# A ninth expert-row ring slot, paid for by aliasing work buffers onto shared areas and dropping the separate MLA mask

A Trainium2 kernel in raw Bass, reviewed for correctness before it was run.

## The reference

~~~python
import math
import jax, jax.numpy as jnp
from jax import lax
import numpy as np
D_MODEL = 1024
BATCH = 1
SEQ = 512
DEPTH = 2
DIFF_HEADS = 4
DIFF_HD = 64
DIFF_W = DIFF_HEADS * 2 * DIFF_HD
MLA_HEADS = 8
MLA_NOPE = 64
MLA_ROPE = 32
MLA_V = 64
MLA_QK = MLA_NOPE + MLA_ROPE
Q_LORA = 256
KV_LORA = 128
MLA_W = MLA_HEADS * MLA_V
ROPE_THETA = 10000.0
CONV_W = 512
CONV_K = 3
N_BRANCH = 3
PEER_HEADS = 8
N_KEYS = 128
N_EXPERTS = N_KEYS * N_KEYS
PEER_DQ = 256
PEER_DK = PEER_DQ // 2
K_SUB = 16
PEER_TOPK = 16
PEER_CHUNK = 128
PLE_DIM = 256
BLOCK_Q = 128
NORM_EPS = 1e-6
NEG_INF = -1e30
IN_SPLITS = (DIFF_W, DIFF_W, DIFF_W, Q_LORA, KV_LORA, MLA_ROPE, CONV_W, CONV_W, CONV_W, N_BRANCH * D_MODEL)
D_IN = 3 * DIFF_W + Q_LORA + KV_LORA + MLA_ROPE + 3 * CONV_W + N_BRANCH * D_MODEL
kernel_name = "hybrid_diffattn_mla_shortconv_peer"
def _rms(x, g):
    xf = x.astype(jnp.float32)
    y = xf * lax.rsqrt(jnp.mean(xf * xf, axis=-1, keepdims=True) + NORM_EPS)
    return (y * g.astype(jnp.float32)).astype(x.dtype)
def _alibi_slopes(n):
    return 2.0 ** (-8.0 * jnp.arange(1, n + 1, dtype=jnp.float32) / n)
def _rope(x, pos):
    half = MLA_ROPE // 2
    freqs = ROPE_THETA ** (-jnp.arange(half, dtype=jnp.float32) / half)
    ang = pos.astype(jnp.float32)[:, None] * freqs[None, :]
    cos, sin = jnp.cos(ang), jnp.sin(ang)
    x1 = x[..., :half].astype(jnp.float32)
    x2 = x[..., half:].astype(jnp.float32)
    out = jnp.concatenate([x1 * cos - x2 * sin, x2 * cos + x1 * sin], axis=-1)
    return out.astype(x.dtype)
def _causal_probs(qb, k, start, scale, slopes):
    nq, nk = qb.shape[-2], k.shape[-2]
    s = jnp.einsum('bhmqd,bhmkd->bhmqk', qb, k).astype(jnp.float32) * scale
    dist = (start + jnp.arange(nq))[:, None] - jnp.arange(nk)[None, :]
    if slopes is not None:
        s = s - slopes[None, :, None, None, None] * jnp.abs(dist).astype(jnp.float32)
    s = jnp.where(dist >= 0, s, NEG_INF)
    return jax.nn.softmax(s, axis=-1)
def _sweep_blocks(block_fn, seq):
    out = lax.map(block_fn, jnp.arange(seq // BLOCK_Q))
    out = jnp.moveaxis(out, 0, 2)
    return out.reshape(out.shape[0], out.shape[1], seq, out.shape[-1])
def _diff_attention(q_raw, k_raw, v_raw, g_q, g_k, lq1, lk1, lq2, lk2, g_sub, lambda_init):
    B, S, _ = q_raw.shape
    q = _rms(q_raw.reshape(B, S, DIFF_HEADS, 2, DIFF_HD), g_q).transpose(0, 2, 3, 1, 4)
    k = _rms(k_raw.reshape(B, S, DIFF_HEADS, 2, DIFF_HD), g_k).transpose(0, 2, 3, 1, 4)
    v = v_raw.reshape(B, S, DIFF_HEADS, 2 * DIFF_HD).transpose(0, 2, 1, 3)
    lam = (jnp.exp(jnp.sum(lq1.astype(jnp.float32) * lk1.astype(jnp.float32)))
           - jnp.exp(jnp.sum(lq2.astype(jnp.float32) * lk2.astype(jnp.float32)))
           + lambda_init)
    slopes = _alibi_slopes(DIFF_HEADS)
    scale = DIFF_HD ** -0.5
    def block(i):
        start = i * BLOCK_Q
        qb = lax.dynamic_slice_in_dim(q, start, BLOCK_Q, axis=3)
        p = _causal_probs(qb, k, start, scale, slopes)
        a = p[:, :, 0] - lam * p[:, :, 1]
        return jnp.einsum('bhqk,bhkd->bhqd', a.astype(v.dtype), v)
    o = _sweep_blocks(block, S)
    o = _rms(o, g_sub) * (1.0 - lambda_init)
    return o.transpose(0, 2, 1, 3).reshape(B, S, DIFF_W)
def _mla(c_q, c_kv, k_rope, g_cq, w_uq, g_ckv, w_ukv, g_q, g_k):
    B, S, _ = c_q.shape
    pos = jnp.arange(S)
    q = (_rms(c_q, g_cq) @ w_uq).reshape(B, S, MLA_HEADS, MLA_QK)
    kv = (_rms(c_kv, g_ckv) @ w_ukv).reshape(B, S, MLA_HEADS, MLA_NOPE + MLA_V)
    k_nope, v = kv[..., :MLA_NOPE], kv[..., MLA_NOPE:]
    k = jnp.concatenate([k_nope, jnp.broadcast_to(k_rope[:, :, None, :], (B, S, MLA_HEADS, MLA_ROPE))], axis=-1)
    q = _rms(q, g_q).transpose(0, 2, 1, 3)
    k = _rms(k, g_k).transpose(0, 2, 1, 3)
    q = jnp.concatenate([q[..., :MLA_NOPE], _rope(q[..., MLA_NOPE:], pos)], axis=-1)[:, :, None]
    k = jnp.concatenate([k[..., :MLA_NOPE], _rope(k[..., MLA_NOPE:], pos)], axis=-1)[:, :, None]
    v = v.transpose(0, 2, 1, 3)
    scale = MLA_QK ** -0.5
    def block(i):
        start = i * BLOCK_Q
        qb = lax.dynamic_slice_in_dim(q, start, BLOCK_Q, axis=3)
        p = _causal_probs(qb, k, start, scale, None)[:, :, 0]
        return jnp.einsum('bhqk,bhkd->bhqd', p.astype(v.dtype), v)
    o = _sweep_blocks(block, S)
    return o.transpose(0, 2, 1, 3).reshape(B, S, MLA_W)
def _short_conv(b_gate, c_gate, xv, conv_w):
    u = c_gate * xv
    S = u.shape[1]
    up = jnp.pad(u, ((0, 0), (CONV_K - 1, 0), (0, 0)))
    y = conv_w[0] * up[:, 0:S]
    for j in range(1, CONV_K):
        y = y + conv_w[j] * up[:, j:j + S]
    return b_gate * y
def _peer(h, w_query, sub_keys, u_tab, v_tab):
    B, S, D = h.shape
    ht = h.reshape(-1, PEER_CHUNK, D)
    def chunk(hc):
        T = hc.shape[0]
        q = (hc @ w_query).reshape(T, PEER_HEADS, 2, PEER_DK)
        s = jnp.einsum('thpd,phnd->thpn', q, sub_keys).astype(jnp.float32)
        top_s, top_i = lax.top_k(s, K_SUB)
        cand = (top_s[:, :, 0, :, None] + top_s[:, :, 1, None, :]).reshape(T, PEER_HEADS, K_SUB * K_SUB)
        best_s, best_c = lax.top_k(cand, PEER_TOPK)
        i1 = jnp.take_along_axis(top_i[:, :, 0], best_c // K_SUB, axis=-1)
        i2 = jnp.take_along_axis(top_i[:, :, 1], best_c % K_SUB, axis=-1)
        expert = i1 * N_KEYS + i2
        gate = jax.nn.softmax(best_s, axis=-1)
        u_sel = u_tab[expert]
        act = jax.nn.gelu(jnp.einsum('thkd,td->thk', u_sel, hc), approximate=False)
        w = (gate * act.astype(jnp.float32)).astype(hc.dtype)
        return jnp.einsum('thk,thkd->td', w, v_tab[expert])
    return lax.map(chunk, ht).reshape(B, S, D)
def _layer(x, p_i, layer_idx, g_mix, w_in, g_diff_q, g_diff_k, lam_q1, lam_k1, lam_q2, lam_k2,
           g_diff_sub, g_cq, w_uq, g_ckv, w_ukv, g_mla_q, g_mla_k, conv_w, w_br_diff, w_br_mla,
           w_br_conv, w_out, g_ffn, w_query, sub_keys, u_experts, v_experts, g_ple, w_ple_gate,
           w_ple_proj):
    B, S, D = x.shape
    lambda_init = 0.8 - 0.6 * math.exp(-0.3 * layer_idx)
    h = _rms(x, g_mix)
    z = h @ w_in
    offsets = np.cumsum(IN_SPLITS)[:-1].tolist()
    dq, dk, dv, cq, ckv, kr, cb, cc, cx, gates = jnp.split(z, offsets, axis=-1)
    y_d = _diff_attention(dq, dk, dv, g_diff_q, g_diff_k, lam_q1, lam_k1, lam_q2, lam_k2, g_diff_sub, lambda_init)
    y_m = _mla(cq, ckv, kr, g_cq, w_uq, g_ckv, w_ukv, g_mla_q, g_mla_k)
    y_c = _short_conv(cb, cc, cx, conv_w)
    g = jax.nn.sigmoid(gates).reshape(B, S, N_BRANCH, D)
    mixed = g[:, :, 0] * (y_d @ w_br_diff) + g[:, :, 1] * (y_m @ w_br_mla) + g[:, :, 2] * (y_c @ w_br_conv)
    x = x + mixed @ w_out
    x = x + _peer(_rms(x, g_ffn), w_query, sub_keys, u_experts, v_experts)
    x = x + jax.nn.sigmoid(_rms(x, g_ple) @ w_ple_gate) * (p_i @ w_ple_proj)
    return x
def setup_inputs(seed: int = 0) -> dict:
    key = jax.random.key(seed)
    ks = jax.random.split(key, 30)
    L, D = DEPTH, D_MODEL
    def nrm(k, shape, scale):
        return jax.random.normal(k, shape, jnp.float32) * scale
    def gain(k, shape):
        return 1.0 + 0.05 * jax.random.normal(k, shape, jnp.float32)
    return {
        "x": nrm(ks[0], (BATCH, SEQ, D), 1.0),
        "p": nrm(ks[1], (DEPTH, BATCH, SEQ, PLE_DIM), 1.0),
        "g_mix": gain(ks[2], (L, D)),
        "w_in": nrm(ks[3], (L, D, D_IN), D ** -0.5),
        "g_diff_q": gain(ks[4], (L, DIFF_HD)),
        "g_diff_k": gain(ks[5], (L, DIFF_HD)),
        "lam_q1": nrm(ks[6], (L, DIFF_HD), 0.1),
        "lam_k1": nrm(ks[7], (L, DIFF_HD), 0.1),
        "lam_q2": nrm(ks[8], (L, DIFF_HD), 0.1),
        "lam_k2": nrm(ks[9], (L, DIFF_HD), 0.1),
        "g_diff_sub": gain(ks[10], (L, 2 * DIFF_HD)),
        "g_cq": gain(ks[11], (L, Q_LORA)),
        "w_uq": nrm(ks[12], (L, Q_LORA, MLA_HEADS * MLA_QK), Q_LORA ** -0.5),
        "g_ckv": gain(ks[13], (L, KV_LORA)),
        "w_ukv": nrm(ks[14], (L, KV_LORA, MLA_HEADS * (MLA_NOPE + MLA_V)), KV_LORA ** -0.5),
        "g_mla_q": gain(ks[15], (L, MLA_QK)),
        "g_mla_k": gain(ks[16], (L, MLA_QK)),
        "conv_w": nrm(ks[17], (L, CONV_K, CONV_W), CONV_K ** -0.5),
        "w_br_diff": nrm(ks[18], (L, DIFF_W, D), DIFF_W ** -0.5),
        "w_br_mla": nrm(ks[19], (L, MLA_W, D), MLA_W ** -0.5),
        "w_br_conv": nrm(ks[20], (L, CONV_W, D), CONV_W ** -0.5),
        "w_out": nrm(ks[21], (L, D, D), D ** -0.5),
        "g_ffn": gain(ks[22], (L, D)),
        "w_query": nrm(ks[23], (L, D, PEER_HEADS * PEER_DQ), D ** -0.5),
        "sub_keys": nrm(ks[24], (L, 2, PEER_HEADS, N_KEYS, PEER_DK), PEER_DK ** -0.5),
        "u_experts": nrm(ks[25], (L, N_EXPERTS, D), D ** -0.5),
        "v_experts": nrm(ks[26], (L, N_EXPERTS, D), PEER_HEADS ** -0.5),
        "g_ple": gain(ks[27], (L, D)),
        "w_ple_gate": nrm(ks[28], (L, D, D), D ** -0.5),
        "w_ple_proj": nrm(ks[29], (L, PLE_DIM, D), PLE_DIM ** -0.5),
    }
def reference(x, p, g_mix, w_in, g_diff_q, g_diff_k, lam_q1, lam_k1, lam_q2, lam_k2, g_diff_sub,
              g_cq, w_uq, g_ckv, w_ukv, g_mla_q, g_mla_k, conv_w, w_br_diff, w_br_mla, w_br_conv,
              w_out, g_ffn, w_query, sub_keys, u_experts, v_experts, g_ple, w_ple_gate, w_ple_proj):
    for i in range(DEPTH):
        x = _layer(x, p[i], i, g_mix[i], w_in[i], g_diff_q[i], g_diff_k[i], lam_q1[i], lam_k1[i],
                   lam_q2[i], lam_k2[i], g_diff_sub[i], g_cq[i], w_uq[i], g_ckv[i], w_ukv[i],
                   g_mla_q[i], g_mla_k[i], conv_w[i], w_br_diff[i], w_br_mla[i], w_br_conv[i],
                   w_out[i], g_ffn[i], w_query[i], sub_keys[i], u_experts[i], v_experts[i],
                   g_ple[i], w_ple_gate[i], w_ple_proj[i])
    return x
_drawn_inputs = setup_inputs
def setup_inputs(seed=0):
    import zlib
    import numpy as np
    out = dict(_drawn_inputs(seed))
    spreads = {}
    factors = {'g_cq': 3.529,
     'g_ckv': 2.713,
     'g_mla_q': 3.8,
     'g_mla_k': 3.265,
     'g_ple': 3.558,
     'lam_q2': 3.579}
    for name, (base, spread) in spreads.items():
        noise = np.random.default_rng([zlib.crc32(name.encode()), seed]).standard_normal(out[name].shape)
        drawn = base * np.exp(spread * noise) if base else spread * noise
        out[name] = __import__('jax').numpy.asarray(drawn.astype(out[name].dtype))
    for name, factor in factors.items():
        out[name] = (out[name] * factor).astype(out[name].dtype)
    return out
~~~

## The kernel before

This version passed the check below.

Parts that the change does not touch are left out, as marked.

~~~python
from contextlib import ExitStack
import numpy as np
import concourse.bass as bass
from concourse import mybir
F32 = mybir.dt.float32
U32 = mybir.dt.uint32
ALU = mybir.AluOpType
ACT = mybir.ActivationFunctionType
AX = mybir.AxisListType.X
P = 128
D = 1024
SEQ = 512
DEPTH = 2
KT = D // P
HALF = 256
STEPS = DEPTH * SEQ // HALF
EPS = 1e-6
MASKED = -1e30
LOWEST = -3e38
HIGHEST = 3e38
DH, DHD = 4, 64
MH, MQK, MNOPE, MROPE, MV = 8, 96, 64, 32, 64
QL, KVL = 256, 128
LATENT = QL + KVL + MROPE
HEADS, TOPK = 8, 16
HP = 2 * HEADS
ROWS = HEADS * TOPK
CANDS = 4 * TOPK + (TOPK - 4) * 4
LAMBDA_INIT = [0.8 - 0.6 * float(np.exp(-0.3 * layer)) for layer in range(DEPTH)]
SLOPES = [2.0 ** (-8.0 * (h + 1) / DH) for h in range(DH)]
RING = 8
STEP_ROWS = 2 * ROWS
DIAGS = 4
COLS = ["g_mix", "g_ple", "g_ffn", "g_dq", "g_dk", "g_dsub", "g_cq", "g_ckv", "g_mq", "g_mk", "conv"]
COL_N = dict(g_mix=KT, g_ple=KT, g_ffn=KT, g_dq=1, g_dk=1, g_dsub=1, g_cq=2, g_ckv=1, g_mq=1, g_mk=1, conv=12)
COL_AT, NCOL = {}, 0
for _name in COLS:
    COL_AT[_name] = NCOL
    NCOL += COL_N[_name]
W_SLOTS = 3
PLE_TILES = [2048, 2048, 1024] * 2
MIX_TILES = [2048, 2048, 2048] * 6
DENSE_TILES = ([2048] * 6 + [2048] * 6 + [4 * LATENT] * 2 + [1536, 1024] + MIX_TILES + [2048] * 4
               + [2048] * HEADS)
NT_PLE, NT_DENSE = len(PLE_TILES), len(DENSE_TILES)
COUNTS = {
# ... lines 47 to 57 left out
TOPK_OPS = [3, 16, 16, 16, 4, 4, 4]
# ... lines 59 to 63 left out
ROWS_IN = {
# ... lines 65 to 71 left out
PE_PART = {"ple_out": 0, "conv_c": 0, "conv_x": 0, "conv_b": 0, "qkv": 0, "latent": 0, "gate_a": 0, "gate_b": 0, "branch_first": 0, "branch_more": 0,
           "out": 0, "query": 0.5, "scores": 0.5, "rank": 0.5, "topk": 1, "taps": 1, "diff_sq": 1, "diff_norm": 1,
           "ple_norm": 1, "x_norm": 1, "ffn_norm": 1, "ple_rstd": 0.5, "ffn_rstd": 0.5, "rows": 0.5, "tail_norm": 0.5, "tail_out": 0.5}
MOST = 2 / 3
TICKS = {"ple_out": 6, "conv_c": 2, "conv_x": 2, "conv_b": 2, "qkv": 4, "latent": 4, "gate_a": 2, "gate_b": 2, "branch_first": 2, "branch_more": 2,
         "out": 4, "query": 2, "tail_out": 3}
ROWS_FIRST = ("ple_norm", "tail_norm", "x_norm", "ffn_norm", "taps", "diff_sq", "diff_norm", "diff_flip", "diff_sub", "mla_norm", "mla_sums",
              "mla_qk", "mla_rope", "mix_turn", "rank", "topk")
TOPK_ROWS, END_ROWS = 2, 7
ROWS_LAST = ("diff_scores", "diff_pv", "mla_scores", "mla_flip", "mla_pv")
class At:
    def __init__(self, base, tiles):
        self.evacs, self.act, self.taken, self.dve = base
        self.tile = tiles
def tiles_done(name, at, pairs):
# ... lines 87 to 113 left out
MIX_EARLY, MIX_LATE = [], [(0, 0), (0, 1), (0, 2), (1, 0), (1, 1), (1, 2)]
MIX_SHARED = [(n, br) for n, br in MIX_EARLY + MIX_LATE if br != 1]
# ... lines 116 to 191 left out
TILES_OF = {"ple_out": 3, "qkv": 2, "latent": 2, "conv_c": 1, "conv_x": 1, "conv_b": 1, "mla_up": 2,
            "gate_b": 2, "branch_first": 1, "branch_more": 1, "out": 2, "query": 1}
def timeline():
    base, tile, plan, where, done, pairs = [0, 0, 0, 0], 0, [], {}, [], 0
    for step in range(-1, STEPS + 1):
# ... lines 197 to 200 left out
        for st in stages:
            at = At(tuple(base), tile)
            where[st] = at
            base = [a + b for a, b in zip(base, counts(st))]
            tiles = TILES_OF.get(st[0], 0) if st[0] != "mla_up" or st[2] else 0
            if tiles:
# ... lines 207 to 211 left out
            if with_rows:
                units = int(STEP_ROWS * spent / whole + 1e-9) - served
                if served < ROWS < served + units:
                    units = ROWS - served
                served += units
            row.append((st, at, units))
        plan.append((step, row, STEP_ROWS - served if with_rows else 0))
    return plan, where, done
PLAN, WHERE, TILE_DONE = timeline()
# ... lines 221 to 230 left out
BY_PE = shares()
PE_BEFORE = [sum(BY_PE[:i]) for i in range(len(BY_PE) + 1)]
class Row:
    def __init__(self, number):
        self.number = number
        self.step, self.in_step = divmod(number, STEP_ROWS)
        self.tile, self.j = divmod(self.in_step, ROWS)
        self.slot, self.lap = number % RING, number // RING
        self.by_pe = BY_PE[number]
        self.pe_before = PE_BEFORE[number]
        self.dve_before = number - self.pe_before
        self.tiles_before = number // ROWS
        self.last = self.j == ROWS - 1
        tile_at, tile_end = number - self.j, number - self.j + ROWS
        self.pe_first = self.pe_before == PE_BEFORE[tile_at]
        self.pe_last = self.pe_before + 1 == PE_BEFORE[tile_end]
class Rows:
    def __init__(self):
        self.next = 0
    def take(self, n):
        rows = [Row(self.next + i) for i in range(n)]
        self.next += n
        return rows
def trunk(nc, a):
    ctx = ExitStack()
    with ctx:
        def sb(name, shape, dt=F32):
            return ctx.enter_context(nc.sbuf_tensor(name, shape, dt))
        def sem(name):
            return ctx.enter_context(nc.semaphore(name))
        x = sb("x", [P, 4, D])
        kept_diff_v = sb("kept_diff_v", [P, 2, 512])
        kept_diff_kT = sb("kept_diff_kT", [P, DH, HALF])
        kept_mla_kT = sb("kept_mla_kT", [P, MH, HALF])
        kept_mla_v = sb("kept_mla_v", [P, 2, 512])
        area_kv = sb("area_kv", [P, 3072])
        h_ffn = sb("h_ffn", [P, 2, D])
        ring = sb("ring", [P, RING, 2 * D])
        wt = sb("wt", [P, W_SLOTS, 2048])
        dist = sb("dist", [P, 512])
        mask = sb("mask", [P, 512])
        ident = sb("ident", [P, P])
        diag = sb("diag", [P, DIAGS, P])
        cols = sb("cols", [P, DEPTH, NCOL])
        mla_rows = sb("mla_rows", [P, DEPTH, 2, MROPE])
        rope_cos = sb("rope_cos", [P, 4, MROPE])
        rope_sin = sb("rope_sin", [P, 4, MROPE])
        iota = sb("iota", [P, TOPK])
        pT = sb("pT", [P, 2, HALF])
        experts = sb("experts", [P, 2, 2, ROWS], U32)
        gate = sb("gate", [P, 2, 2, ROWS])
        dots = sb("dots", [P, ROWS])
        weight = sb("weight", [P, ROWS])
        tail = sb("tail", [P, 4, 2])
        lam = sb("lam", [P, DEPTH, 4])
        dq_gain = sb("dq_gain", [P, DEPTH, DH])
        mq_gain = sb("mq_gain", [P, DEPTH])
        dsub_gain = sb("dsub_gain", [P, DEPTH])
        stats = sb("stats", [P, 128])
        scratch = sb("scratch", [P, 512])
        area_h = sb("area_h", [P, 2048])
        area_b = sb("area_b", [P, 5120])
        area_e = sb("area_e", [P, 2048])
        area_f = sb("area_f", [P, 1024])
        area_y = sb("area_y", [P, 2, 512])
        area_t = sb("area_t", [P, 3072])
        rstd_ffn = sb("rstd_ffn", [P, 2])
        hT = area_h[:, :].rearrange("p (k t) -> p k t", k=KT)
        normed = area_b[:, 0:2048].rearrange("p (t n) -> p t n", t=2)
        z = area_b[:, 0:2048].rearrange("p (c t n) -> p c t n", c=2, t=2)
        qm = area_b[:, 0:1536].rearrange("p (t h d) -> p t h d", t=2, h=MH)
        km = area_b[:, 1536:3072].rearrange("p (t h d) -> p t h d", t=2, h=MH)
        diff_qT = area_b[:, 3072:4096].rearrange("p (h t) -> p h t", h=DH)
        mla_qT = area_b[:, 3072:5120].rearrange("p (h t) -> p h t", h=MH)
        mixed = normed
        mixedT = area_b[:, 3072:5120].rearrange("p (k t) -> p k t", k=KT)
        queryT = area_b[:, 0:4096].rearrange("p (c t) -> p c t", c=HP)
        squares = area_e[:, :]
        conv_cT = area_b[:, 0:1024].rearrange("p (c t) -> p c t", c=4)
        conv_bT = area_b[:, 1024:2048].rearrange("p (c t) -> p c t", c=4)
        diff_prob = [area_e[:, 0:1024], area_e[:, 1024:2048], area_b[:, 2048:3072]]
        diff_prob = [b.rearrange("p (m k) -> p m k", m=2) for b in diff_prob]
        mla_prob = [area_e[:, 512 * b:512 * (b + 1)] for b in range(4)]
        gates = area_e[:, :].rearrange("p (b t n) -> p b t n", b=2, t=2)
        key_scores = area_e[:, :].rearrange("p (c n) -> p c n", c=HP)
        cqT = area_f[:, 0:512].rearrange("p (k t) -> p k t", k=2)
        ckvT = area_f[:, 512:768]
        probT = area_f[:, :].rearrange("p (b k q) -> p b k q", b=2, q=P)
        mix_gates = [area_b[:, 2048:3072], area_e[:, 0:1024], area_e[:, 1024:2048]]
        mix_gates = [b.rearrange("p (t n) -> p t n", t=2) for b in mix_gates]
        head_gate = ring[:, 0, 0:1024].rearrange("p (t n) -> p t n", t=2)
        def gates_at(d, n, br):
            if (d, n, br) == (0, 0, 0):
# ... lines 324 to 326 left out
        latent = area_t[:, 1040:1040 + 2 * LATENT].rearrange("p (t n) -> p t n", t=2)
        diff_v = [kept_diff_v[:, :, :], area_kv[:, 0:1024].rearrange("p (t n) -> p t n", t=2)]
        diff_kT = [kept_diff_kT[:, :, :], area_kv[:, 1024:2048].rearrange("p (h k) -> p h k", h=DH)]
        mla_kT = [kept_mla_kT[:, :, :], area_kv[:, 0:2048].rearrange("p (h k) -> p h k", h=MH)]
        mla_v = [kept_mla_v[:, :, :], area_kv[:, 2048:3072].rearrange("p (t n) -> p t n", t=2)]
        ydT = area_t[:, 0:1024].rearrange("p (k t) -> p k t", k=4)
        ymT = area_t[:, 1024:2048].rearrange("p (k t) -> p k t", k=4)
        ycT = area_t[:, 2048:3072].rearrange("p (k t) -> p k t", k=4)
        conv_u = area_t[:, 0:4 * (HALF + 2)].rearrange("p (k t) -> p k t", k=4)
        cand = area_t[:, 0:2048]
        top_v = area_t[:, 2048:2560].rearrange("p (t c k) -> p t c k", t=2, c=HP)
# ... lines 338 to 346 left out
        exps = area_y[:, 0, 256:384].rearrange("p (h k) -> p h k", h=HEADS)
        lam_in = area_b[:, 4096:4096 + 4 * DHD * DEPTH].rearrange("p (l c d) -> p l c d", l=DEPTH, c=4)
        tail_wt = [area_t[:, 0:2048], area_b[:, 2048:4096], area_b[:, 4096:5120]]
        ss = stats[:, 0:32]
# ... lines 351 to 357 left out
        ps_act = ctx.enter_context(nc.psum_tensor("ps_act", [P, 3, 512], F32))
        ps_dve = ctx.enter_context(nc.psum_tensor("ps_dve", [P, 3, 512], F32))
        ps_sum = ctx.enter_context(nc.psum_tensor("ps_sum", [P, 2, 512], F32))
# ... lines 361 to 368 left out
        keys_loaded = sem("keys_loaded")
        consts_made = sem("consts_made")
        for_act = sem("bank_for_act")
        for_dve = sem("bank_for_dve")
# ... lines 373 to 387 left out
        tail_loaded = sem("tail_loaded")
        def col(name, layer, i=0):
            j = COL_AT[name] + i
            return cols[:, layer, j:j + 1]
        block = ctx.enter_context(nc.Block())
        N_CONSTS, N_TABLES = 2, 4
        @block.sync
        def _(sp):
# ... lines 396 to 413 left out
            for step in range(-1, STEPS + 1):
                done, d = step - 1, step + 1
                if done >= 0:
                    if done >= 1:
                        sp.wait_ge(for_dve, WHERE[("ple_out", done - 1, 1)].taken + 2)
                    half = done % 2
                    sp.dma_start(pT[:, :, :], a["pT"][done // 2, :, :, half * HALF:(half + 1) * HALF])\
                        .then_inc(pT_loaded, 16)
                    if done < STEPS - 1:
# ... lines 423 to 442 left out
                if done >= 2:
                    for t in range(2):
                        for n in range(2):
                            sp.wait_ge(dve_ops, WHERE[("ple_out", done, 1)].dve + 2 if done < STEPS - 1
                                       else WHERE[("tail_out", done, t, n)].dve + 1)
                            ns = slice(n * 512, (n + 1) * 512)
                            sp.dma_start(a["out"][2 * (done % 2) + t, :, ns], x[:, 2 * (done % 2) + t, ns]).then_inc(stored, 16)
            sp.wait_ge(stored, 16 * 8)
        @block.gpsimd
        def _(pool):
            pool.iota(dist[:, :], [[1, 512]], base=-384, channel_multiplier=-1,
                      allow_small_or_imprecise_dtypes=True).then_inc(consts_made, 1)
            pool.memset(mask[:, :], 0.0).then_inc(consts_made, 1)
            pool.iota(iota[:, :], [[1, TOPK]], base=0, channel_multiplier=0,
                      allow_small_or_imprecise_dtypes=True).then_inc(consts_made, 1)
            pool.wait_ge(consts_made, 3)
            for m in (dist, mask):
                pool.affine_select(out=m[:, :], in_=m[:, :], compare_op=ALU.is_ge, fill=MASKED, base=384,
                                   pattern=[[-1, 512]], channel_multiplier=1).then_inc(consts_made, 1)
            for number in range(STEPS * STEP_ROWS):
                row = Row(number)
                if row.j == 0:
                    pool.wait_ge(experts_ready, row.tiles_before + 1)
                if number >= RING:
                    former = Row(number - RING)
                    if former.by_pe:
                        pool.wait_ge(pe_rows, former.pe_before + 1)
                    else:
                        pool.wait_ge(dve_rows, former.dve_before + 1)
                pool.indirect_dma_start(
                    ring[:, row.slot, :], None, a[f"uv{row.step // 2}"][:, :],
                    bass.IndirectOffsetOnAxis(ap=experts[:, row.step % 2, row.tile, row.j:row.j + 1], axis=0))\
                    .then_inc(landed[row.slot], 16)
        @block.scalar
        def _(act):
            n_bank = 0
            n_evac = 0
            n_op = 0
            def evac(out, in_, func=ACT.Copy, scale=1.0, last=True):
                nonlocal n_bank, n_evac, n_op
                act.wait_ge(for_act, n_bank + 1)
                ins = act.activation(out, in_, func, scale=scale)
                if last:
                    n_bank += 1
# ... lines 487 to 505 left out
            def norm(at, d, gain, to=squares[:, 0:D]):
# ... lines 507 to 511 left out
                for k in range(KT):
                    evac(hT[:, k, :], bank(HALF), scale=col(gain, d // 2, k))
            def turned(at, d, gain):
                act.wait_ge(dve_ops, at.dve)
# ... lines 516 to 518 left out
                for k in range(KT):
                    evac(hT[:, k, :], bank(HALF), scale=col(gain, d // 2, k))
                for t in range(2):
                    if t:
# ... lines 523 to 630 left out
            def mla_scores(at, d, i):
                b, w = i % 4, width_of(d, i // MH)
                act.wait_ge(taken, at.taken + 1)
                p = mla_prob[b][:, 0:w]
                op(p, p, ACT.Exp, bias=neg_top[:, b, 0:1], scale=-1.0, accum_out=total[:, b, 0:1])
            def mla_flip(at, d, i):
                w = width_of(d, i // MH)
                evac(probT[:, i % 2, 0:w // P, :].rearrange("p k q -> p (k q)"), bank(w))
            def mla_pv(at, d, i):
                t, h = divmod(i, MH)
                act.wait_ge(dve_ops, WHERE[("mla_flip", d, i)].dve + 1)
                evac(area_y[:, t, h * MV:(h + 1) * MV], bank(MV), scale=inv[:, i % 4, 0:1])
            def mla_out(at, d, t):
                evac(ymT[:, :, t * P:(t + 1) * P], bank().rearrange("p (k t) -> p k t", k=4))
            def sigmoids(at, d, n, br, t):
                if (n, br) in MIX_SHARED[1:]:
# ... lines 647 to 649 left out
                    act.wait_ge(dve_ops, free.dve + (2 if br0 else 0))
                evac(gates_at(d, n, br)[:, t, :], bank(), ACT.Tanh, scale=0.5)
            def gate_a(at, d, n, br):
                sigmoids(at, d, n, br, 0)
            def gate_b(at, d, n, br):
                sigmoids(at, d, n, br, 1)
            def mix_turn(at, d):
                for k in range(KT):
                    evac(mixedT[:, k, :], bank(HALF), scale=0.5)
            def out(at, d, n):
                pass
            def ffn_norm(at, d):
                turned(at, d, "g_ffn")
            def query(at, d, i):
                for c in range(2):
                    evac(queryT[:, 2 * i + c, :], bank(HALF))
            def scores(at, d, i):
                act.wait_ge(act_ops, at.act)
# ... lines 668 to 671 left out
                for t in range(2):
                    first = 4 * (i % 4) + 2 * t
                    evac(key_scores[:, first:first + 2, :].rearrange("p c n -> p (c n)"), bank(2 * P),
                         scale=rstd_ffn[:, t:t + 1])
            def nothing(at, d, *more):
                pass
# ... lines 678 to 689 left out
            def serve(n):
                for row in rows.take(n):
                    j = slice(row.j, row.j + 1)
                    act.wait_ge(dots_ready, row.number + 1)
                    if row.by_pe:
                        to = diag[:, row.pe_before % DIAGS, :]
                        if row.pe_before >= DIAGS:
                            act.wait_ge(pe_rows, row.pe_before - DIAGS + 1)
                        act.activation(to, ident[:, :], ACT.Gelu, scale=dots[:, j]).then_inc(gelu_ready, 1)
                        act.wait_ge(gelu_ready, row.number + 1)
                        act.activation(to, to, ACT.Copy, scale=gate[:, row.step % 2, row.tile, j]).then_inc(diag_ready, 1)
                    else:
                        act.activation(dots[:, j], dots[:, j], ACT.Gelu).then_inc(gelu_ready, 1)
                        act.wait_ge(gelu_ready, row.number + 1)
                        act.activation(weight[:, j], dots[:, j], ACT.Copy, scale=gate[:, row.step % 2, row.tile, j])\
                            .then_inc(weight_ready, 1)
            act.wait_ge(consts_loaded, 16 * N_CONSTS)
            def make_lambda():
                act.wait_ge(consts_made, 5 + 1)
                act.activation(lam[:, :, 0:2], lam[:, :, 0:2], ACT.Exp).then_inc(consts_made, 1)
            for step, row, rest in PLAN:
                for (name, d, *more), at, units in row:
                    assert (n_evac, n_op) == (at.evacs, at.act), (name, d, more, n_evac, n_op, at.evacs, at.act)
                    serve(units)
                    stage[name](at, d, *more)
                    if (name, d) == ("x_norm", 0):
                        make_lambda()
                serve(rest)
        @block.vector
        def _(dve):
            n_bank = 0
            n_op = 0
            def op(ins):
                nonlocal n_op
                ins.then_inc(dve_ops, 1)
                n_op += 1
            def take(ins):
                nonlocal n_bank
                ins.then_inc(taken, 1)
# ... lines 729 to 743 left out
            def norm(at, d):
# ... lines 745 to 753 left out
                for t in range(2):
                    op(dve.tensor_scalar(normed[:, t, :], x[:, g0 + t, :], rstd[:, t:t + 1], None, ALU.mult))
            def ple_norm(at, d):
                pass
# ... lines 758 to 761 left out
            def ple_out(at, d, n):
                g0 = 2 * (d % 2)
                link()
                for t in range(2):
                    dve.wait_ge(evacs, at.evacs + t + 1)
                    take(dve.scalar_tensor_tensor(product[:, t, :], gates[:, n, t, :], 1.0, bank(), ALU.add, ALU.mult))
                dve.wait_ge(taken, n_bank)
                for t in range(2):
                    xs = x[:, g0 + t, n * 512:(n + 1) * 512]
                    op(dve.scalar_tensor_tensor(xs, product[:, t, :], 0.5, xs, ALU.mult, ALU.add))
            def tail_norm(at, d, t):
                dve.wait_ge(sum_added, 2 * d + t + 1)
# ... lines 774 to 822 left out
            def diff_norm(at, d):
                flat = area_b[:, 0:2048]
                link()
                mean(mean_sq, ss, DHD)
                dve.wait_ge(act_ops, at.act + 1)
                op(dve.reciprocal(rstd[:, :], root))
                link()
                groups = flat.rearrange("p (g d) -> p g d", d=DHD)
                op(dve.tensor_tensor(groups, groups, rstd[:, :].unsqueeze(2).to_broadcast([P, 32, DHD]), ALU.mult))
            def window(m, d, t):
                g = 2 * (d % 2) + t
                return m[:, 384 - g * P:512]
            def diff_scores(at, d, i):
# ... lines 836 to 839 left out
                for m in range(2):
                    take(dve.tensor_tensor_reduce(diff_prob[b][:, m, 0:w], bank(w), window(dist, d, t), -SLOPES[h], HIGHEST,
                                                  ALU.add, ALU.min, neg_top[:, b, m:m + 1]))
            def diff_flip(at, d, i):
# ... lines 844 to 852 left out
            def diff_sub(at, d, t):
                y = area_y[:, t, :]
                dve.wait_ge(evacs, WHERE[("diff_pv", d, 2 * DH - 1)].evacs + 1)
                link()
                op(dve.tensor_tensor(scratch[:, :], y, y, ALU.mult))
                link()
                op(dve.tensor_reduce(ss[:, 0:4], scratch[:, :].rearrange("p (g d) -> p g d", d=P), AX, ALU.add))
                link()
                mean(mean_sq[:, 0:4], ss[:, 0:4], P)
# ... lines 862 to 877 left out
            kr = latent[:, :, QL + KVL:LATENT]
            q16 = area_b[:, 0:1536].rearrange("p (g d) -> p g d", d=MQK)
            k16 = area_b[:, 1536:3072].rearrange("p (g d) -> p g d", d=MQK)[:, :, 0:MNOPE]
            def mla_sums(at, d):
                sq = area_e[:, 0:1536].rearrange("p (g d) -> p g d", d=MQK)
                sk = area_e[:, 0:1024].rearrange("p (g d) -> p g d", d=MNOPE)
                dve.wait_ge(evacs, at.evacs)
                dve.wait_ge(act_ops, at.act)
                link()
                op(dve.tensor_tensor(sq, q16, q16, ALU.mult))
                link()
                op(dve.tensor_reduce(ss[:, 0:16], sq, AX, ALU.add))
                link()
                op(dve.tensor_tensor(sk, k16, k16, ALU.mult))
                link()
                op(dve.tensor_reduce(ss[:, 16:32], sk, AX, ALU.add))
                kr2 = scratch[:, 0:64].rearrange("p (t d) -> p t d", t=2)
                op(dve.tensor_tensor(kr2, kr, kr, ALU.mult))
                link()
                op(dve.tensor_reduce(ss_rope, kr2, AX, ALU.add))
                link()
                kss = ss[:, 16:32].rearrange("p (t h) -> p t h", t=2)
                op(dve.tensor_tensor(kss, kss, ss_rope.unsqueeze(2).to_broadcast([P, 2, MH]), ALU.add))
                link()
                mean(mean_sq, ss, MQK)
            def mla_qk(at, d):
                gq, gk = mla_rows[:, d // 2, 0, :], mla_rows[:, d // 2, 1, :]
                dve.wait_ge(act_ops, at.act + 1)
                op(dve.reciprocal(rstd[:, :], root))
                link()
                op(dve.tensor_tensor(q16, q16, rstd[:, 0:16].unsqueeze(2).to_broadcast([P, 16, MQK]), ALU.mult))
                op(dve.tensor_tensor(k16, k16, rstd[:, 16:32].unsqueeze(2).to_broadcast([P, 16, MNOPE]), ALU.mult))
                link()
                turning = q16[:, :, MNOPE:MQK]
                op(dve.tensor_tensor(turning, turning, gq.unsqueeze(1).to_broadcast([P, 16, MROPE]), ALU.mult))
                op(dve.tensor_tensor(kr, kr, gk.unsqueeze(1).to_broadcast([P, 2, MROPE]), ALU.mult))
            def mla_rope(at, d):
                g0 = 2 * (d % 2)
                link()
                krs = scratch[:, 64:128].rearrange("p (t d) -> p t d", t=2)
                cos, sin = rope_cos[:, g0:g0 + 2, :], rope_sin[:, g0:g0 + 2, :]
                hr = MROPE // 2
                op(dve.tensor_tensor(krs[:, :, 0:hr], kr[:, :, hr:MROPE], sin[:, :, 0:hr], ALU.mult))
                op(dve.tensor_tensor(krs[:, :, hr:MROPE], kr[:, :, 0:hr], sin[:, :, hr:MROPE], ALU.mult))
                link()
                op(dve.tensor_tensor(kr, kr, cos, ALU.mult))
                link()
                op(dve.tensor_tensor(kr, kr, krs, ALU.add))
                link()
                for t in range(2):
                    r = rstd[:, 16 + MH * t:16 + MH * (t + 1)].unsqueeze(2).to_broadcast([P, MH, MROPE])
                    op(dve.tensor_tensor(km[:, t, :, MNOPE:MQK], kr[:, t, :].unsqueeze(1).to_broadcast([P, MH, MROPE]),
                                         r, ALU.mult))
                turned = scratch[:, :].rearrange("p (t h d) -> p t h d", t=2, h=MH)
                for t in range(2):
                    xr = qm[:, t, :, MNOPE:MQK]
                    s = rope_sin[:, g0 + t, :].unsqueeze(1).to_broadcast([P, MH, MROPE])
                    op(dve.tensor_tensor(turned[:, t, :, 0:hr], xr[:, :, hr:MROPE], s[:, :, 0:hr], ALU.mult))
                    op(dve.tensor_tensor(turned[:, t, :, hr:MROPE], xr[:, :, 0:hr], s[:, :, hr:MROPE], ALU.mult))
                link()
                for t in range(2):
                    xr = qm[:, t, :, MNOPE:MQK]
                    c = rope_cos[:, g0 + t, :].unsqueeze(1).to_broadcast([P, MH, MROPE])
                    op(dve.tensor_tensor(xr, xr, c, ALU.mult))
                link()
                for t in range(2):
                    xr = qm[:, t, :, MNOPE:MQK]
                    op(dve.tensor_tensor(xr, xr, turned[:, t, :, :], ALU.add))
            def mla_scores(at, d, i):
                t = i // MH
                b, w = i % 4, (2 * (d % 2) + t + 1) * P
                dve.wait_ge(evacs, WHERE[("mla_flip", d, i - 4)].evacs + 1 if i >= 4 else at.evacs)
                take(dve.tensor_tensor_reduce(mla_prob[b][:, 0:w], bank(w), window(mask, d, t), -1.0, HIGHEST,
                                              ALU.add, ALU.min, neg_top[:, b, 0:1]))
            def mla_flip(at, d, i):
                b = i % 4
                dve.wait_ge(act_ops, WHERE[("mla_scores", d, i)].act + 1)
                if i >= 4:
                    dve.wait_ge(evacs, WHERE[("mla_pv", d, i - 4)].evacs + 1)
                op(dve.reciprocal(inv[:, b, 0:1], total[:, b, 0:1]))
            def branch(at, d, n, br):
                g = gates_at(d, n, br)
                for t in range(2):
                    dve.wait_ge(evacs, WHERE[("gate_b" if t else "gate_a", d, n, br)].evacs + 1)
                    to = mixed[:, t, n * 512:(n + 1) * 512] if br == 0 else g[:, t, :]
                    take(dve.scalar_tensor_tensor(to, g[:, t, :], 1.0, bank(), ALU.add, ALU.mult))
                if br:
                    dve.wait_ge(taken, n_bank)
# ... lines 966 to 968 left out
            def out(at, d, n):
                for t in range(2):
                    xs = x[:, 2 * (d % 2) + t, n * 512:(n + 1) * 512]
                    take(dve.tensor_tensor(xs, bank(), xs, ALU.add))
            def ffn_norm(at, d):
                pass
# ... lines 975 to 989 left out
            def topk(at, d, t, part):
# ... lines 991 to 1017 left out
                elif part == 3:
# ... lines 1019 to 1023 left out
                    by_16, by_4 = part_i[:, 0, :], part_i[:, 1, :]
                    op(dve.tensor_scalar(part_u[:, 0, :], number, 4, None, ALU.logical_shift_right))
                    op(dve.tensor_scalar(part_u[:, 1, :], number, 2, None, ALU.logical_shift_right))
                    op(dve.tensor_scalar(by_16, number, 128.0, None, ALU.mult))
                    link()
                    op(dve.tensor_scalar(place, part_u[:, :, :], 128.0, None, ALU.mult))
                    link()
                    op(dve.scalar_tensor_tensor(place[:, 0, :], place[:, 1, :], -12.0 * 128, place[:, 0, :], ALU.add, ALU.max))
# ... lines 1032 to 1046 left out
                else:
# ... lines 1048 to 1055 left out
                    link()
                    op(dve.tensor_tensor(gate[:, d % 2, t, :].rearrange("p (h k) -> p h k", h=HEADS), exps,
                                         esum.unsqueeze(2).to_broadcast([P, HEADS, TOPK]), ALU.mult))
            stage = dict(ple_norm=ple_norm, ple_rstd=ple_rstd, ffn_rstd=ffn_rstd, ple_out=ple_out, x_norm=x_norm, qkv=nothing, latent=nothing,
# ... lines 1060 to 1077 left out
            def dot(row):
                dve.wait_ge(landed[row.slot], 16 * (row.lap + 1))
                if row.j == 0:
                    dve.wait_ge(h_ready, row.tiles_before + 1)
                u = ring[:, row.slot, 0:D]
                dve.scalar_tensor_tensor(u, u, 1.0, h_ffn[:, row.tile, :], ALU.mult, ALU.mult,
                                         accum_out=dots[:, row.j:row.j + 1]).then_inc(dots_ready, 1)
            def add_row():
                row = waiting.pop(0)
                xs = x[:, 2 * (row.step % 2) + row.tile, :]
                dve.wait_ge(weight_ready, row.dve_before + 1)
                if row.dve_before:
                    dve.wait_ge(dve_rows, row.dve_before)
                dve.scalar_tensor_tensor(xs, ring[:, row.slot, D:2 * D], weight[:, row.j:row.j + 1], xs, ALU.mult, ALU.add)\
                    .then_inc(dve_rows, 1)
            def add_sum():
                row = ended.pop(0)
                while waiting and waiting[0].number <= row.number:
                    add_row()
                xs = x[:, 2 * (row.step % 2) + row.tile, :]
                dve.wait_ge(pe_rows, PE_BEFORE[row.number + 1])
                dve.wait_ge(dve_rows, row.number + 1 - PE_BEFORE[row.number + 1])
                dve.tensor_tensor(xs, ps_sum[:, :, :].rearrange("p b n -> p (b n)"), xs, ALU.add).then_inc(sum_added, 1)
            def serve(n, last=False):
                if n and ended:
                    add_sum()
                for row in rows.take(n):
                    dot(row)
                    if waiting:
# ... lines 1107 to 1115 left out
                        add_row()
                    while ended:
                        add_sum()
            dve.wait_ge(consts_loaded, 16 * N_CONSTS)
            n_setup = 0
            def make(ins):
                nonlocal n_setup
                ins.then_inc(setup_done, 1)
                n_setup += 1
                dve.wait_ge(setup_done, n_setup)
            def make_tables():
                dve.wait_ge(tables_loaded, 16 * N_TABLES)
                dve.wait_ge(consts_made, 5)
                products = scratch[:, 0:4 * DHD].rearrange("p (l c d) -> p l c d", l=DEPTH, c=2)
                pairs = lam_in.rearrange("p l (c two) d -> p l c two d", two=2)
                for layer in range(DEPTH):
                    make(dve.tensor_tensor(products[:, layer, :, :], pairs[:, layer, :, 0, :], pairs[:, layer, :, 1, :], ALU.mult))
                for layer in range(DEPTH):
                    make(dve.tensor_reduce(lam[:, layer, 0:2], products[:, layer, :, :], AX, ALU.add))
                    for h in range(DH):
                        make(dve.tensor_scalar(dq_gain[:, layer, h:h + 1], col("g_dq", layer), float(DHD) ** -0.5 / SLOPES[h], None, ALU.mult))
                    make(dve.tensor_scalar(mq_gain[:, layer:layer + 1], col("g_mq", layer), float(MQK) ** -0.5, None, ALU.mult))
                    make(dve.tensor_scalar(dsub_gain[:, layer:layer + 1], col("g_dsub", layer), 1.0 - LAMBDA_INIT[layer],
                                           None, ALU.mult))
                dve.memset(scratch[:, 0:1], 0.0).then_inc(consts_made, 1)
                dve.wait_ge(consts_made, 7)
                for layer in range(DEPTH):
                    make(dve.tensor_tensor(lam[:, layer, 2:3], lam[:, layer, 1:2], lam[:, layer, 0:1], ALU.subtract))
                    make(dve.tensor_scalar(lam[:, layer, 3:4], lam[:, layer, 2:3], LAMBDA_INIT[layer], None, ALU.subtract))
            for step, row, rest in PLAN:
                with_rows = 0 <= step < STEPS
                if with_rows:
                    make_h(step)
                for (name, d, *more), at, units in row:
                    assert (n_bank, n_op) == (at.taken, at.dve), (name, d, more, n_bank, n_op, at.taken, at.dve)
                    serve(units)
                    stage[name](at, d, *more)
                    if (name, d) == ("x_norm", 0):
# ... lines 1154 to 1157 left out
        def _(pe):
# ... lines 1159 to 1177 left out
            def tile(k=0):
                slot, use = (n_tile + k) % W_SLOTS, (n_tile + k) // W_SLOTS
                pe.wait_ge(w_loaded[slot], 16 * (use + 1))
                return wt[:, slot, :]
            def release(n):
                nonlocal n_tile
# ... lines 1184 to 1186 left out
            def add_row(row):
# ... lines 1188 to 1190 left out
                for b in range(2):
                    ins = pe.matmul(ps_sum[:, b, :], diag[:, row.pe_before % DIAGS, :],
                                    ring[:, row.slot, D + b * 512:D + (b + 1) * 512], start=row.pe_first, stop=row.pe_last)
                ins.then_inc(pe_rows, 1)
            def add_rows(queue, n):
# ... lines 1196 to 1207 left out
            def serve(name, n):
                late.extend(fresh)
                fresh[:] = rows.take(n)
                beat[:] = [0, 0, TICKS.get(name, 1)]
                if name in ROWS_FIRST:
# ... lines 1213 to 1518 left out
def _layer_columns(w, layer):
# ... lines 1520 to 1523 left out
    return np.concatenate([
        split(w["g_mix"][layer]), split(w["g_ple"][layer]), split(w["g_ffn"][layer]),
        np.tile(w["g_diff_q"][layer], 2)[:, None], np.tile(w["g_diff_k"][layer], 2)[:, None],
# ... lines 1527 to 1531 left out
def kernel(**inputs):
# ... lines 1533 to 1556 left out
    aps = {k[3:]: nc.dram_tensor(k, v.shape, F32, kind="ExternalInput").ap() for k, v in arrays.items()}
    aps["out"] = nc.dram_tensor("out_x", (4, P, D), F32, kind="ExternalOutput").ap()
# ... lines 1559 to 1562 left out
~~~

## The change

The change deepens the expert-row ring from eight to nine slots so that one more gather can be in flight. To pay for it, `pT` moves into an idle part of `area_kv`, `scratch` moves into `area_e`, and the separate `weight` and `mask` tensors go away. The row weight is now formed in place in `dots`. MLA reuses the ALiBi `dist` table as its causal mask: q is scaled up by 2^60 and the scores are scaled back down, so the distances vanish in rounding and only the masked fill survives.

~~~diff
--- before.py
+++ after.py
@@ -17,8 +17,9 @@
 EPS = 1e-6
 MASKED = -1e30
 LOWEST = -3e38
 HIGHEST = 3e38
+MLA_UP = 2.0 ** 60
 DH, DHD = 4, 64
 MH, MQK, MNOPE, MROPE, MV = 8, 96, 64, 32, 64
 QL, KVL = 256, 128
 LATENT = QL + KVL + MROPE
@@ -27,9 +28,9 @@
 ROWS = HEADS * TOPK
 CANDS = 4 * TOPK + (TOPK - 4) * 4
 LAMBDA_INIT = [0.8 - 0.6 * float(np.exp(-0.3 * layer)) for layer in range(DEPTH)]
 SLOPES = [2.0 ** (-8.0 * (h + 1) / DH) for h in range(DH)]
-RING = 8
+RING = 9
 STEP_ROWS = 2 * ROWS
 DIAGS = 4
 COLS = ["g_mix", "g_ple", "g_ffn", "g_dq", "g_dk", "g_dsub", "g_cq", "g_ckv", "g_mq", "g_mk", "conv"]
 COL_N = dict(g_mix=KT, g_ple=KT, g_ffn=KT, g_dq=1, g_dk=1, g_dsub=1, g_cq=2, g_ckv=1, g_mq=1, g_mk=1, conv=12)
@@ -267,35 +268,33 @@
         h_ffn = sb("h_ffn", [P, 2, D])
         ring = sb("ring", [P, RING, 2 * D])
         wt = sb("wt", [P, W_SLOTS, 2048])
         dist = sb("dist", [P, 512])
-        mask = sb("mask", [P, 512])
         ident = sb("ident", [P, P])
         diag = sb("diag", [P, DIAGS, P])
         cols = sb("cols", [P, DEPTH, NCOL])
         mla_rows = sb("mla_rows", [P, DEPTH, 2, MROPE])
         rope_cos = sb("rope_cos", [P, 4, MROPE])
         rope_sin = sb("rope_sin", [P, 4, MROPE])
         iota = sb("iota", [P, TOPK])
-        pT = sb("pT", [P, 2, HALF])
         experts = sb("experts", [P, 2, 2, ROWS], U32)
         gate = sb("gate", [P, 2, 2, ROWS])
         dots = sb("dots", [P, ROWS])
-        weight = sb("weight", [P, ROWS])
         tail = sb("tail", [P, 4, 2])
         lam = sb("lam", [P, DEPTH, 4])
         dq_gain = sb("dq_gain", [P, DEPTH, DH])
         mq_gain = sb("mq_gain", [P, DEPTH])
         dsub_gain = sb("dsub_gain", [P, DEPTH])
         stats = sb("stats", [P, 128])
-        scratch = sb("scratch", [P, 512])
         area_h = sb("area_h", [P, 2048])
         area_b = sb("area_b", [P, 5120])
         area_e = sb("area_e", [P, 2048])
         area_f = sb("area_f", [P, 1024])
         area_y = sb("area_y", [P, 2, 512])
         area_t = sb("area_t", [P, 3072])
         rstd_ffn = sb("rstd_ffn", [P, 2])
+        pT = area_kv[:, 2048:2560].rearrange("p (k t) -> p k t", k=2)
+        scratch = area_e[:, 1024:1536]
         hT = area_h[:, :].rearrange("p (k t) -> p k t", k=KT)
         normed = area_b[:, 0:2048].rearrange("p (t n) -> p t n", t=2)
         z = area_b[:, 0:2048].rearrange("p (c t n) -> p c t n", c=2, t=2)
         qm = area_b[:, 0:1536].rearrange("p (t h d) -> p t h d", t=2, h=MH)
@@ -451,15 +450,13 @@
         @block.gpsimd
         def _(pool):
             pool.iota(dist[:, :], [[1, 512]], base=-384, channel_multiplier=-1,
                       allow_small_or_imprecise_dtypes=True).then_inc(consts_made, 1)
-            pool.memset(mask[:, :], 0.0).then_inc(consts_made, 1)
             pool.iota(iota[:, :], [[1, TOPK]], base=0, channel_multiplier=0,
                       allow_small_or_imprecise_dtypes=True).then_inc(consts_made, 1)
-            pool.wait_ge(consts_made, 3)
-            for m in (dist, mask):
-                pool.affine_select(out=m[:, :], in_=m[:, :], compare_op=ALU.is_ge, fill=MASKED, base=384,
-                                   pattern=[[-1, 512]], channel_multiplier=1).then_inc(consts_made, 1)
+            pool.wait_ge(consts_made, 2)
+            pool.affine_select(out=dist[:, :], in_=dist[:, :], compare_op=ALU.is_ge, fill=MASKED, base=384,
+                               pattern=[[-1, 512]], channel_multiplier=1).then_inc(consts_made, 1)
             for number in range(STEPS * STEP_ROWS):
                 row = Row(number)
                 if row.j == 0:
                     pool.wait_ge(experts_ready, row.tiles_before + 1)
@@ -700,13 +697,13 @@
                         act.activation(to, to, ACT.Copy, scale=gate[:, row.step % 2, row.tile, j]).then_inc(diag_ready, 1)
                     else:
                         act.activation(dots[:, j], dots[:, j], ACT.Gelu).then_inc(gelu_ready, 1)
                         act.wait_ge(gelu_ready, row.number + 1)
-                        act.activation(weight[:, j], dots[:, j], ACT.Copy, scale=gate[:, row.step % 2, row.tile, j])\
+                        act.activation(dots[:, j], dots[:, j], ACT.Copy, scale=gate[:, row.step % 2, row.tile, j])\
                             .then_inc(weight_ready, 1)
             act.wait_ge(consts_loaded, 16 * N_CONSTS)
             def make_lambda():
-                act.wait_ge(consts_made, 5 + 1)
+                act.wait_ge(consts_made, 3 + 1)
                 act.activation(lam[:, :, 0:2], lam[:, :, 0:2], ACT.Exp).then_inc(consts_made, 1)
             for step, row, rest in PLAN:
                 for (name, d, *more), at, units in row:
                     assert (n_evac, n_op) == (at.evacs, at.act), (name, d, more, n_evac, n_op, at.evacs, at.act)
@@ -890,9 +887,9 @@
                 link()
                 op(dve.tensor_tensor(sk, k16, k16, ALU.mult))
                 link()
                 op(dve.tensor_reduce(ss[:, 16:32], sk, AX, ALU.add))
-                kr2 = scratch[:, 0:64].rearrange("p (t d) -> p t d", t=2)
+                kr2 = area_e[:, 1536:1600].rearrange("p (t d) -> p t d", t=2)
                 op(dve.tensor_tensor(kr2, kr, kr, ALU.mult))
                 link()
                 op(dve.tensor_reduce(ss_rope, kr2, AX, ALU.add))
                 link()
@@ -913,9 +910,9 @@
                 op(dve.tensor_tensor(kr, kr, gk.unsqueeze(1).to_broadcast([P, 2, MROPE]), ALU.mult))
             def mla_rope(at, d):
                 g0 = 2 * (d % 2)
                 link()
-                krs = scratch[:, 64:128].rearrange("p (t d) -> p t d", t=2)
+                krs = area_e[:, 1600:1664].rearrange("p (t d) -> p t d", t=2)
                 cos, sin = rope_cos[:, g0:g0 + 2, :], rope_sin[:, g0:g0 + 2, :]
                 hr = MROPE // 2
                 op(dve.tensor_tensor(krs[:, :, 0:hr], kr[:, :, hr:MROPE], sin[:, :, 0:hr], ALU.mult))
                 op(dve.tensor_tensor(krs[:, :, hr:MROPE], kr[:, :, 0:hr], sin[:, :, hr:MROPE], ALU.mult))
@@ -946,9 +943,9 @@
             def mla_scores(at, d, i):
                 t = i // MH
                 b, w = i % 4, (2 * (d % 2) + t + 1) * P
                 dve.wait_ge(evacs, WHERE[("mla_flip", d, i - 4)].evacs + 1 if i >= 4 else at.evacs)
-                take(dve.tensor_tensor_reduce(mla_prob[b][:, 0:w], bank(w), window(mask, d, t), -1.0, HIGHEST,
+                take(dve.tensor_tensor_reduce(mla_prob[b][:, 0:w], bank(w), window(dist, d, t), -1.0 / MLA_UP, HIGHEST,
                                               ALU.add, ALU.min, neg_top[:, b, 0:1]))
             def mla_flip(at, d, i):
                 b = i % 4
                 dve.wait_ge(act_ops, WHERE[("mla_scores", d, i)].act + 1)
@@ -1087,9 +1084,9 @@
                 xs = x[:, 2 * (row.step % 2) + row.tile, :]
                 dve.wait_ge(weight_ready, row.dve_before + 1)
                 if row.dve_before:
                     dve.wait_ge(dve_rows, row.dve_before)
-                dve.scalar_tensor_tensor(xs, ring[:, row.slot, D:2 * D], weight[:, row.j:row.j + 1], xs, ALU.mult, ALU.add)\
+                dve.scalar_tensor_tensor(xs, ring[:, row.slot, D:2 * D], dots[:, row.j:row.j + 1], xs, ALU.mult, ALU.add)\
                     .then_inc(dve_rows, 1)
             def add_sum():
                 row = ended.pop(0)
                 while waiting and waiting[0].number <= row.number:
@@ -1124,22 +1121,22 @@
                 n_setup += 1
                 dve.wait_ge(setup_done, n_setup)
             def make_tables():
                 dve.wait_ge(tables_loaded, 16 * N_TABLES)
-                dve.wait_ge(consts_made, 5)
-                products = scratch[:, 0:4 * DHD].rearrange("p (l c d) -> p l c d", l=DEPTH, c=2)
+                dve.wait_ge(consts_made, 3)
+                products = ring[:, 2, 0:4 * DHD].rearrange("p (l c d) -> p l c d", l=DEPTH, c=2)
                 pairs = lam_in.rearrange("p l (c two) d -> p l c two d", two=2)
                 for layer in range(DEPTH):
                     make(dve.tensor_tensor(products[:, layer, :, :], pairs[:, layer, :, 0, :], pairs[:, layer, :, 1, :], ALU.mult))
                 for layer in range(DEPTH):
                     make(dve.tensor_reduce(lam[:, layer, 0:2], products[:, layer, :, :], AX, ALU.add))
                     for h in range(DH):
                         make(dve.tensor_scalar(dq_gain[:, layer, h:h + 1], col("g_dq", layer), float(DHD) ** -0.5 / SLOPES[h], None, ALU.mult))
-                    make(dve.tensor_scalar(mq_gain[:, layer:layer + 1], col("g_mq", layer), float(MQK) ** -0.5, None, ALU.mult))
+                    make(dve.tensor_scalar(mq_gain[:, layer:layer + 1], col("g_mq", layer), float(MQK) ** -0.5 * MLA_UP, None, ALU.mult))
                     make(dve.tensor_scalar(dsub_gain[:, layer:layer + 1], col("g_dsub", layer), 1.0 - LAMBDA_INIT[layer],
                                            None, ALU.mult))
-                dve.memset(scratch[:, 0:1], 0.0).then_inc(consts_made, 1)
-                dve.wait_ge(consts_made, 7)
+                dve.memset(ring[:, 2, 0:1], 0.0).then_inc(consts_made, 1)
+                dve.wait_ge(consts_made, 5)
                 for layer in range(DEPTH):
                     make(dve.tensor_tensor(lam[:, layer, 2:3], lam[:, layer, 1:2], lam[:, layer, 0:1], ALU.subtract))
                     make(dve.tensor_scalar(lam[:, layer, 3:4], lam[:, layer, 2:3], LAMBDA_INIT[layer], None, ALU.subtract))
             for step, row, rest in PLAN:
~~~

## The check

The check is the build for the chip, then a run in the instruction-level simulator with its race detector on. The run must end, and the outputs must be finite and agree with the reference within bounds. The ways it can end:

A. it passes
B. a data race: two accesses to the same memory (SBUF, PSUM or DRAM) that nothing orders, a PSUM bank conflict among them
C. a semaphore race: a wait that different increments can meet, or an increment or clear that is not ordered with a wait and can change what the wait sees
D. deadlock or hang: instructions wait on each other for ever, whether the build finds the cycle, the simulator stops, or the run times out
E. NaN or inf turns up in an output or on the way
F. wrong values: finite, but they differ from the reference by more than the check allows
G. a read of memory that was never written or still holds another tile's data, or an access out of bounds
H. the build refuses the kernel: no space, an operand or instruction that the hardware rules do not allow, or a check of the builder such as low-precision accumulation
I. the chip stops the program with an error

## The review, before the run

**Space.** Summing the printed `sb` calls after the change gives 224,792 bytes per partition, 1,536 more than before. Trn2 has 229,376 active bytes. The older version already exceeded the usual 208 KiB, so a smaller DMA scratch must be configured. With 4 KiB of scratch the limit is about 220 KiB, which fits. Without the freed 512-byte `weight` it would miss the limit, which suggests the total was counted.

**`consts_made`.** Pool now increments three times: two iotas, `wait_ge(consts_made, 2)`, one select. DVE waits for 3 and its memset makes 4. ACT waits for `3 + 1` and makes 5, and DVE waits for 5. Each value can be reached in only one way.

**Ring of 9.** `slot`, `lap`, the `former` row and `landed[row.slot]` all derive from `RING`. 256 is not a multiple of 9, but `Row` counts globally, so steps may start at any slot. An extra slot relaxes the Pool waits.

`products` and the dummy memset use `ring[:, 2, ...]` in the head. DVE waits for each through `make` or `consts_made`. The first gather into slot 2 comes after `experts_ready`, much later on DVE. `head_gate` is in slot 0.

**`dots` in place.** ACT's Gelu is followed by `wait_ge(gelu_ready, row.number + 1)`, then Copy, then `weight_ready`, on which `add_row` waits. Column j is rewritten by row n+128. That row cannot land before row n+119 has been consumed, and rows are consumed in order, so `add_row(n)` is finished.

**`pT` in `area_kv[2048:2560]`.** This is the first half of `mla_v[1]`, live only for odd d.
- Load after MLA: at step 1 the DMA for done=0 has no explicit wait. SP should already have issued the weight tiles of d=1 through three slots. The last query tile needs an earlier query tile released, and PE reaches that only after `mla_pv` of d=1. The same holds for step 3 after d=3.
- Overwrite after read: at step 2 `ple_out(1)` reads `pT` before PE runs `mla_up` for d=3. The evacuation into `mla_v[1]` waits for a bank PE filled afterwards.
- `diff_v`, `diff_kT` and `mla_kT` end at column 2048.

**`scratch` in `area_e[1024:1536]`.** This is map 0 of `diff_prob[1]`, and also `mla_prob[2]`.
- `diff_sub` first waits for the evacuation of the last `diff_pv`, so every PE read of the probabilities is over. `link()` covers DVE's own earlier writes.
- `mla_sums` writes `sq` in 0:1536. `kr2` at 1536:1600 is disjoint from it, so that buffer had to leave `scratch`. The stage waits for `at.evacs` and `at.act`.
- `mla_rope` starts with `link()`. `turned` (1024:1536) and `krs` (1600:1664) are disjoint.
- `mla_scores` overwrites both, after `wait_ge(evacs, at.evacs)`. Those evacuations include the transposed q and k, which depend on the finished rope.
- ACT's default `norm` output is `squares[:, 0:D]`, columns 0:1024, beside `scratch`.

**Numerics.** `mq_gain` carries 2^60, an exact power of two. Scores reach about 121·2^60 = 1.4e20, far below 1e30 and below fp32 overflow. Adding `dist`, at most 511 in magnitude, shifts the logit by at most 4.4e-16. Multiplying by `-1.0 / MLA_UP` is exact. Masked entries become +8.7e11 before the negated exponential, which gives 0. `window(dist, ...)` has the same width as the mask window. `diff_scores` already uses this add, scale, min form. The old gain also had to apply the attention scale to all 96 q dimensions, so the factor reaches the rope part too.

**Least trust.** The lowest confidence is in uses of `scratch` in lines not shown (rest of `diff_sub`, `mla_norm`, ACT's stages), since `area_e` is shared by ACT, DVE and PE. `cqT` shares `area_f` with `probT`, so MLA's norm output must follow the diff attention; this makes a clash unlikely. Next is the `pT` load, which relies on weight-tile waits rather than one of its own.

Chances: A 0.79, B 0.09, C 0.01, D 0.02, E 0.01, F 0.04, G 0.01, H 0.02, I 0.01.

Forecast: A.

## The result

The version passed the check. It also gave the right result on a Trainium2 chip.

## Why

No run with a part left out is shown, so the account rests on the printed lines and the one pass. Every slip named below is not run.

**`dots` as the row weight.** ACT now rewrites the column that DVE's `dot` filled, behind `act.wait_ge(gelu_ready, row.number + 1)`. DVE reads it only after `dve.wait_ge(weight_ready, row.dve_before + 1)`. Row n+128 uses the same column. Pool issues gathers in order, and the gather of row n+9 already waited for row n's `pe_rows` or `dve_rows` count. `dot` of row n+128 waits for its own, later gather, so row n is finished. A ring deeper than 128 rows would lose this protection.

**The MLA mask.** The add in `tensor_tensor_reduce` comes before the scale. A score near 121 becomes about 1.4e20. The kept distances reach at most 511, which is 4.4e-16 of a logit once `-1.0 / MLA_UP` is applied. The fill of -1e30 still dominates and becomes 8.7e11 before the negated exponential, whose result is zero. Both factors are powers of two, so in range they do not round.
- Left at factor 1, the distance would have biased logits by up to 511.
- Near 2^100, scores of about 1e32 would have swamped the fill and masking would have failed.

**`scratch` inside `area_e`.** Columns 1024:1536 are also part of `diff_prob[1]` and all of `mla_prob[2]`.
- `diff_sub` begins with `dve.wait_ge(evacs, WHERE[("diff_pv", d, 2 * DH - 1)].evacs + 1)`. That names the last of the eight products, for both query tiles, so no probability is still needed. With a separate `scratch` the squares could not have reached the probabilities.
- In `mla_rope`, `turned` fills 1024:1536 and `krs` sits at 1600:1664.
- `mla_scores` first overwrites those columns after `at.evacs` evacuations. By the order of the stages these should include the transposed q and k built from the finished rope; the lines that evacuate them are left out.

**`pT` inside `area_kv`.** Columns 2048:2560 belong to `mla_v[1]`, used for odd `d`; the other three views stop at column 2048. The load for `done` 0 has no wait of its own in the printed lines, since the printed `for_dve` wait starts at `done >= 1`. The race detector accepted it, so something orders it after the value reads of `d` 1. The likely cause is the chain of weight tiles SP issued before, but those lines are left out.

**Setup.** Pool raises `consts_made` to 3, DVE's memset makes 4 and ACT's exponential makes 5. The waits are 2, 3, `3 + 1` and 5. An old wait of 3 in Pool, or of `5 + 1` in ACT, would have hung. `products` uses ring slot 2, and its reads are closed by `make` before the first gather, which needs `experts_ready`.

**Space.** The ring costs 8,192 bytes per partition and the removed tensors return 6,656, so the total rises by 1,536, to 224,792 for the printed `sb` calls. The build accepted it.

**Not settled.** The printed lines do not show the body of `link()`, the SP weight loop, or the reserve that makes the total legal. The pass covers their sum, not each order separately.

## On a chip

The race detector found no unordered pair of accesses, those to the shared areas included, but the simulator follows one modelled timing, and its model of the gathers, now up to nine in flight, need not match the chip; the Trainium skill, "DMA: Bandwidth & Descriptors", says nothing orders DMAs across the 16 engines except completion semaphores, and the code waits on `landed[row.slot]` per slot. The run on a Trainium2 chip gave the right result, which covers the timings of that run only.

## The review in hindsight

The forecast was right. The deciding steps were the ones that named, for each moved buffer, the old owner of its columns and the wait (for `pT`, a presumed chain of waits) that ends that owner's use, together with the numbers for the 2^60 scale.

Two steps were weaker than they read. "`sq` in 0:1536 … so that buffer had to leave `scratch`" does not follow. `sq` has been reduced, and a `link()` passed, before `kr2` is written, and `sk` covers only 0:1024; if `link()` waits for DVE's earlier operations, as its use suggests, `kr2` could have stayed.

"rows are consumed in order" is also loose, because PE and DVE rows count on separate semaphores. Pool's in-order issue proves the point directly: the gather of row n+9 waited for row n.

The 4 KiB scratch size was a guess, as was the remark that the total had been counted. Neither was needed for the forecast.

## What to carry to other kernels

When a private buffer becomes a view of a shared area, list every other view of the same columns and find, for each switch of owner in both directions, the wait that ends the last read or write. Waits that served the old layout may cover the new one, but that must be shown from their counts. When an operation that raises a counting semaphore is removed, recount every wait on it in every engine. When a scale is used to make a term vanish, check both ends: the unwanted term must fall below significance, and the fill, once scaled back, must still exceed the whole spread of the scores by enough for the masked exponential to vanish. Check too that the scaled values do not overflow.
